# A change to a kernel

A Trainium2 kernel in raw Bass. Each change is traced through the code before it is run; then its result is given, and at the end why.

## The inputs

From the reference program:

~~~python
D_MODEL = 2048
BATCH = 1
SEQ = 256
DEPTH = 1
HEAD_DIM = 128
N_HEADS_DSA = 8
N_HEADS_MOBA = 8
KV_LATENT = 256
IDX_HEADS = 16
IDX_DIM = 64
DSA_TOPK_MAX = 256
MOBA_BLOCK = 256
MOBA_TOPK_MAX = 3
N_MEM = 256
N_HEADS_MEM = 4
D_FF = -(-8 * D_MODEL // (3 * 256)) * 256
ATTN_Q_BLOCK = 128
MOBA_Q_BLOCK = 64
DSA_WIDTH = N_HEADS_DSA * HEAD_DIM
MOBA_WIDTH = N_HEADS_MOBA * HEAD_DIM
MEM_WIDTH = N_HEADS_MEM * HEAD_DIM
SPLIT_SIZES = (DSA_WIDTH, KV_LATENT, IDX_HEADS * IDX_DIM, IDX_DIM, IDX_HEADS,
               MOBA_WIDTH, MOBA_WIDTH, MOBA_WIDTH, D_MODEL, D_MODEL)
IN_WIDTH = sum(SPLIT_SIZES)
ALPHA = (2.0 * DEPTH) ** 0.25
BETA = (8.0 * DEPTH) ** -0.25
LN_EPS = 1e-5
CHUNK = 64
Q_BLOCK = 128
N_HEADS = 4
BRANCH_W = N_HEADS * HEAD_DIM
N_BRANCH = 3
LEFT_CHUNKS = 8
BAND = (LEFT_CHUNKS + 1) * CHUNK
MAX_REL = 128
N_REL = 2 * MAX_REL + 1
QKVG_COLS = N_BRANCH * 4 * BRANCH_W
IN_COLS = QKVG_COLS + N_HEADS + N_BRANCH * D_MODEL
EPS = 1e-6
NEG = -1e30
def setup_inputs(seed=0):
    out = dict(first_inputs(seed))
    for name, value in second_inputs(seed + 1).items():
        if name != "x":
            out[name + "_2"] = value
    return out
def setup_inputs(seed=0):
    import zlib
    import numpy as np
    out = dict(_drawn_inputs(seed))
    spreads = {}
    factors = {'b_gate': 8.0,
     'kv_norm_g': 8.0,
     'idx_k_norm_g': 8.0,
     'idx_k_norm_b': 8.0,
     'norm_g_2': 7.067,
     'b_f_2': 64.0,
     'b_gate_2': 8.0,
     'qk_norm_g_2': 8.0}
    for name, (base, spread) in spreads.items():
        noise = np.random.default_rng([zlib.crc32(name.encode()), seed]).standard_normal(out[name].shape)
        drawn = base * np.exp(spread * noise) if base else spread * noise
        out[name] = __import__('jax').numpy.asarray(drawn.astype(out[name].dtype))
    for name, factor in factors.items():
        out[name] = (out[name] * factor).astype(out[name].dtype)
    return out
~~~

## The kernel

This version passes the check below. Parts that the changes do not touch are left out, as marked.

~~~python
from contextlib import ExitStack, contextmanager
import concourse.bass as bass
from concourse import mybir
F32 = mybir.dt.float32
F32R = mybir.dt.float32r
ACT = mybir.ActivationFunctionType
ALU = mybir.AluOpType
AX = mybir.AxisListType
ds = bass.ds
P = 128
S = 256
R = S // P
D = 2048
KT = D // P
HD = 128
NB = 512
GK = 2
SLOTS = 4
AHEAD = 2
H_DSA, H_MOBA, H_MEM, H_B2 = 8, 8, 4, 4
# ... lines 21 to 23 left out
BR_W = H_B2 * HD
# ... lines 25 to 27 left out
SCALE = HD ** -0.5
# ... lines 29 to 35 left out
C_LAT = C_QDSA + H_DSA * HD
# ... lines 37 to 39 left out
C_VM = C_QM + 2 * H_MOBA * HD
C_GA = C_VM + H_MOBA * HD
# ... lines 42 to 52 left out
TOKENS = {
    "pe": ("s_done", "t_done", "x_done", "o_done"),
    "act": ("x_ready", "pt_ready", "idx_read"),
    "dve": ("s_read", "o_free", "relu_used"),
# ... lines 57 to 59 left out
        self.engine, self.per, self.local, self.loop_at = engine, per, {}, None
        self.base = {name: 1 for names in TOKENS.values() for name in names}
    def value(self, name, back=0):
        fixed = self.base.get(name, 0) + self.local.get(name, 0) - back
        if self.loop_at is None:
            return fixed
        i, key = self.loop_at
        step = self.per.get((key, name), 0)
        assert fixed > 0 or step == 0 or self.per.get("counting"), (key, name, fixed)
        return fixed + i * step if step else fixed
    def next(self, name, n=1):
        self.local[name] = self.local.get(name, 0) + n
        return self.value(name)
# ... lines 73 to 94 left out
def two_blocks(nc, a, out, per):
    ctx = ExitStack()
    with ctx:
        def sb(name, shape, dt=F32):
            return ctx.enter_context(nc.sbuf_tensor("b_" + name, shape, dt))
        sems = {}
        def sem(name):
            if name not in sems:
                sems[name] = ctx.enter_context(nc.semaphore("s_" + name))
            return sems[name]
# ... lines 105 to 111 left out
        ident = sb("ident", [P, P])
# ... lines 113 to 116 left out
        nat = sb("nat", [P, R, NB])
        logits = sb("logits", [P, 2, NB])
        probs_t = sb("probs_t", [P, NB])
        aux_a = sb("aux_a", [P, NB])
        aux_b = sb("aux_b", [P, NB])
        q_st = sb("q_st", [P, S])
        v_st = sb("v_st", [P, R, HD])
# ... lines 124 to 126 left out
        logf = sb("logf", [P, R, H_B2])
        f_a = sb("f_a", [P, R, H_B2])
        f_b = sb("f_b", [P, R, H_B2])
        c_q = sb("c_q", [P, R, H_B2])
        stats = sb("stats", [P, R, 4, 6])
        mv = sb("mv", [P, R, 2])
        sd = sb("sd", [P, R * 4])
        rstd = sb("rstd", [P, R * 4])
# ... lines 135 to 140 stand in the diff
            with ExitStack() as own:
                return [own.enter_context(nc.sbuf_tensor("b_" + n, s, t)) for n, s, t in shapes]
        (qi_st, relu_s, score, lat_nat, lat_t, kidx2, kidx_t, w_uk_st, w_uv_st, bias_d, bias_m, w_idx, kv_g,
         ik_g, ik_b) = shared(
            ("qi_st", [P, 2, S], F32),
            ("relu_s", [P, CW], F32),
            ("score", [P, CW], F32),
            ("lat_nat", [P, R, LAT], F32),
# ... lines 149 to 152 left out
            ("w_uv_st", [P, 2, HD], F32),
# ... lines 154 to 168 left out
        (qkm_t, vm, qi_t, qd_t, oh, ol, gate_a) = shared(
            ("qkm_t", [P, 2 * H_MOBA, S], F32), ("vm", [P, R, H_MOBA * HD], F32),
# ... lines 171 to 174 left out
        (mem_nat, mem_hi, mem_lo, kmem_t, vmem) = shared(
            ("mem_nat", [P, R, D], F32), ("mem_hi", [P, KT, S], F32R), ("mem_lo", [P, KT, S], F32R),
            ("kmem_t", [P, H_MEM, S], F32), ("vmem", [P, R, H_MEM * HD], F32))
        (qmem_t, om_h, om_l) = shared(
            ("qmem_t", [P, H_MEM, S], F32), ("om_h", [P, H_MEM, S], F32R), ("om_l", [P, H_MEM, S], F32R))
        (ff_h, ff_l) = shared(("ff_h", [P, 4 * 4, S], F32R), ("ff_l", [P, 4 * 4, S], F32R))
        (q2_t, k2_t, v2, s2_t, y_h, y_l, gate2, merged2) = shared(
            ("q2_t", [P, H_B2, S], F32), ("k2_t", [P, H_B2, S], F32), ("v2", [P, R, BR_W], F32),
            ("s2_t", [P, H_B2, S], F32), ("y_h", [P, H_B2, S], F32R), ("y_l", [P, H_B2, S], F32R),
            ("gate2", [P, R, D], F32), ("merged2", [P, R, D], F32))
# ... lines 185 to 190 stand in the diff
            return x.rearrange("p a n -> p (a n)")
        def width(g):
            return NB if not isinstance(g, int) or g >= KT // GK else FIRST_W
        @block.sync
        def _(sp):
            c = Counts("sp", per)
            def group(w, row, col, n=NB):
                slot = c.local.get("g", 0) + (c.base.get("g", 0))
# ... lines 199 to 202 left out
                for at, width_, to in ((col, n, 0),) if n == NB else ((C_LAT, LAT, 0), (C_KIDX, KIDX_W, LAT)):
                    src = w[row:row + GK * P, ds(at, width_)].rearrange("(t p) n -> p t n", p=P)
                    sp.dma_start(stage[:, slot, :, to:to + width_], src).then_inc(sem(f"landed{slot}"), 16)
# ... lines 206 to 258 left out
        def _(pool):
            c = Counts("pool", per)
            def load(dst, src, name, **how):
                pool.dma_start(dst, src, **how).then_inc(sem(name), 16)
            def rows(v):
                return v.partition_broadcast(P)
            pool.memset(ident[:, :], 0.0).then_inc(sem("pool_step"), 1)
            pool.wait_ge(sem("pool_step"), c.next("pool_step"))
            pool.affine_select(out=ident[:, :], in_=ident[:, :], compare_op=ALU.not_equal, fill=1.0,
                               base=0, pattern=[[-1, P]], channel_multiplier=1).then_inc(sem("ident"), 1)
# ... lines 269 to 320 left out
            with c.loop(pool, "dsa", H_DSA - 1) as i:
# ... lines 322 to 324 left out
                pool.wait_ge(sem("o_done"), c.next("o_done"))
                load(w_uv_st[:, :, :], a["w_uv"][ds((i + 1) * LAT, LAT), :].rearrange("(t p) n -> p t n", p=P),
                     "uv")
            def stage_heads(name, n, q_src, v_src):
                with c.loop(pool, name, n) as i:
                    pool.wait_ge(sem("s_done"), i + c.at(name + "s"))
                    pool.tensor_copy(q_st[:, :], flat(q_src[:, ds(i, 1), :])).then_inc(sem("q_staged"), 1)
                    pool.wait_ge(sem("o_done"), i + c.at(name + "o"))
                    pool.tensor_copy(v_st[:, :, :], v_src[:, :, ds(i * HD, HD)]).then_inc(sem("v_staged"), 1)
# ... lines 334 to 362 left out
            for m in range(3):
                pool.wait_ge(sem("norm_ready"), m + 1)
                for n in (2, 3):
# ... lines 366 to 371 left out
                    for r in range(R):
                        x = x_res[:, r, cols]
                        pool.wait_ge(sem("pool_step"), c.value("pool_step", 1))
                        pool.tensor_tensor(x, x, vec_a[:, cols], ALU.mult).then_inc(sem("pool_step"), 1)
# ... lines 376 to 388 left out
            for n in range(3):
# ... lines 390 to 395 left out
                if n == 0:
                    pool.wait_ge(sem("s_read"), c.at("forget"))
                    for h in range(H_B2):
                        for lo, hi in TILE_COLS:
                            src = bass.AP(tensor=ext.tensor, offset=ext.offset + h * (2 * S - 1) + P,
# ... lines 401 to 406 left out
        def _(pe):
            c = Counts("pe", per)
            mm, T = nc.tensor.matmul, nc.tensor.transpose
# ... lines 410 to 480 left out
            def scores(pairs):
                pe.wait_ge(sem("s_read"), c.value("s_read"))
# ... lines 483 to 488 left out
            def turn_probs():
                pe.wait_ge(sem("p_ready"), c.next("p_ready"))
                pe.wait_ge(sem("pt_ready"), c.value("pt_ready"))
                for j in range(3):
                    ins = T(ps[:, PT, j * P:(j + 1) * P], logits[:, 0, j * P:(j + 1) * P], ident[:, :])
                ins.then_inc(sem("t_done"), 1)
# ... lines 495 to 498 left out
            def outputs():
                pe.wait_ge(sem("pt_ready"), c.value("pt_ready"))
                pe.wait_ge(sem("o_free"), c.value("o_free"))
                pe.wait_ge(sem("v_staged"), c.next("v_staged"))
                weigh(OT, 0, v_st[:, 0, :], v_st[:, 1, :]).then_inc(sem("o_done"), 1)
# ... lines 504 to 506 left out
            pe.wait_ge(sem("ident"), 1)
# ... lines 508 to 518 left out
            T(ps[:, TP, S:S + P], kidx2[:, 0, :], ident[:, :]).then_inc(sem("tp_done"), 1)
            for r in range(R):
                for ct in range(2):
                    ins = T(ps[:, TP + 1, ct * S + r * P:ct * S + (r + 1) * P],
                            lat_nat[:, r, ct * P:(ct + 1) * P], ident[:, :])
# ... lines 524 to 528 left out
            with c.loop(pe, "qk_m", 4):
                pe.wait_ge(sem("qi_staged"), c.next("qi_staged"))
                def index_head(j):
# ... lines 532 to 536 left out
                    for t, (lo, hi) in enumerate(TILE_COLS):
                        ins = mm(ps[:, AUX, lo:hi], qi_st[half, n // 2, t * P:(t + 1) * P],
# ... lines 539 to 546 left out
            with c.loop(pe, "dsa", 4) as i:
                def query_latent(h):
                    pe.wait_ge(sem("uk"), c.next("uk", 16))
                    pe.wait_ge(sem("x_ready"), c.value("x_ready"))
                    for ct in range(2):
                        ins = mm(ps[:, AUX, ct * S:(ct + 1) * S], w_uk_st[:, ct * P:(ct + 1) * P],
# ... lines 553 to 555 left out
                def lat_scores():
                    pe.wait_ge(sem("x_ready"), c.value("x_ready"))
                    scores([(aux_a[:, ct * S:(ct + 1) * S], lambda n, ct=ct: lat_t[:, ct, 0:n])
                            for ct in range(2)])
                def lat_outputs():
                    pe.wait_ge(sem("pt_ready"), c.value("pt_ready"))
                    pe.wait_ge(sem("x_ready"), c.value("x_ready"))
                    for ct in range(2):
                        ins = weigh(AUX, ct * S, lat_nat[:, 0, ct * P:(ct + 1) * P],
# ... lines 565 to 567 left out
                def value_up():
                    pe.wait_ge(sem("uv"), c.next("uv", 16))
                    pe.wait_ge(sem("x_ready"), c.value("x_ready"))
                    pe.wait_ge(sem("o_free"), c.value("o_free"))
                    for ct in range(2):
                        ins = mm(ps[:, OT, 0:S], w_uv_st[:, ct, :], aux_b[:, ct * S:(ct + 1) * S],
                                 start=ct == 0, stop=ct == 1)
                    ins.then_inc(sem("o_done"), 1)
                    c.next("o_free")
# ... lines 577 to 596 left out
            pe.wait_ge(sem("o_free"), c.value("o_free"))
# ... lines 598 to 618 left out
            pe.wait_ge(sem("o_free"), c.value("o_free"))
# ... lines 620 to 625 left out
            with c.loop(pe, "w_out", 3):
                weights()
            pe.wait_ge(sem("mem"), 16)
            feed_weights(mem_nat, lambda t: None, hi=mem_hi, lo=mem_lo)
            turn(left)
            weights(hi=mem_hi, lo=mem_lo)
            feed_weights(x_res, normed(0))
            turn(left)
# ... lines 634 to 662 stand in the diff
            for b in range(4):
                weights(kts=4, hi=om_h, lo=om_l)
            def turn_last(j):
                if j == 0:
                    turn(left)
            for f0, nf in FFN_PARTS:
                if f0 == 0:
                    feed_weights(x_res, normed(1))
# ... lines 671 to 685 left out
            def forget_logits(j):
# ... lines 687 to 689 left out
                for kt in range(KT):
                    for x in (x_hi, x_lo):
                        ins = mm(ps[0:2 * H_B2, AUX, 0:S], wf2[:, kt, :], x[:, kt, :],
                                 start=kt == 0 and x is x_hi, stop=kt == KT - 1 and x is x_lo)
                ins.then_inc(sem("f_done"), 1)
            for n in range(3):
                def turn_at_3(j):
                    if j == 3:
                        turn(nat_ready)
                    if n == 0 and j == 4:
                        pe.wait_ge(sem("f_nat"), 1)
                        for r in range(R):
                            ins = T(ps[:, AUX, S + r * 8:S + (r + 1) * 8], f_t[:, r * P:(r + 1) * P],
                                    ident[0:2 * H_B2, 0:2 * H_B2])
# ... lines 704 to 707 left out
                def forget_at(j):
                    if n == 0 and j == 0:
                        pe.wait_ge(sem("logf_ready"), 1)
                        mm(ps[:, AUX, 0:4], upto[:, 0, 0:P], logf[:, 0, :], start=True, stop=True)
                        mm(ps[:, AUX, 4:8], upto[:, 0, P:S], logf[:, 0, :], start=True, stop=False)
                        mm(ps[:, AUX, 4:8], upto[:, 1, P:S], logf[:, 1, :], start=False, stop=True)\
                            .then_inc(sem("f_done"), 1)
                    if n == 0 and j % 2 == 1:
                        pe.wait_ge(sem("ck_in"), c.next("ck_in"))
                        for t in range(R):
                            ins = mm(ps[:, AUX, 0:S], ones[:, :], aux_a[:, t * S:(t + 1) * S],
# ... lines 719 to 733 left out
                with c.loop(pe, f"branch{n}", 4) as i:
# ... lines 735 to 742 left out
                    def stick(j):
                        if j == 0:
                            pe.wait_ge(sem("q_staged"), c.next("q_staged"))
                            pe.wait_ge(sem("s_read"), c.value("s_read"))
                            for t, (lo, hi) in enumerate(((0, S), (S, CW))):
                                ins = mm(ps[:, SC, lo:hi], q_st[:, t * P:(t + 1) * P],
                                         q2_t[:, ds(i, 1), t * P:S], start=True, stop=True)
                            ins.then_inc(sem("s_done"), 1)
                            c.next("s_read")
                        if j == 3:
                            pe.wait_ge(sem("p_ready"), c.next("p_ready"))
                            mm(ps[:, PT, 0:S], lower[:, :], aux_b[:, 0:S], start=True, stop=False)
                            mm(ps[:, PT, P:S], ones[:, :], aux_b[:, S:CW], start=False, stop=True)
                            mm(ps[:, PT, S:CW], lower[:, :], aux_b[:, S:CW], start=True, stop=True)\
                                .then_inc(sem("t_done"), 1)
                            c.next("pt_ready")
# ... lines 759 to 761 left out
                pe.wait_ge(sem("o_free"), c.value("o_free"))
# ... lines 763 to 772 left out
        def _(act):
# ... lines 774 to 801 left out
            def evac(dst, func=ACT.Copy, nat_free=True, scale=None):
                for r in range(R):
# ... lines 804 to 807 left out
                    act.activation(dst(r), ps[:, ACC + r, :], func, scale=by).then_inc(sem(f"tile_out{r}"), 1)
# ... lines 809 to 815 left out
            def hi_batch(dst, t, scale=None):
# ... lines 817 to 819 left out
                else:
                    for k in range(2):
                        ins = act.activation(dst[:, k, :], ps[:, TP + t % 2, k * S:(k + 1) * S], ACT.Identity,
                                             scale=scale[:, 2 * t + k:2 * t + k + 1])
# ... lines 824 to 839 left out
            def exps():
                act.wait_ge(sem("nmax"), c.next("nmax"))
                c.next("s_read")
                for t, (lo, hi) in enumerate(TILE_COLS):
                    ins = act.activation(logits[:, 0, lo:hi], logits[:, 0, lo:hi], ACT.Exp,
                                         bias=nmax[:, t:t + 1], accum_out=rsum[:, t:t + 1])
                ins.then_inc(sem("exp_done"), 1)
            def probs_out(used):
                act.wait_ge(sem("t_done"), c.next("t_done"))
                act.wait_ge(sem(used), c.value(used))
                act.activation(probs_t[:, 0:CW], ps[:, PT, 0:CW], ACT.Copy).then_inc(sem("pt_ready"), 1)
            def out_hi(dst):
                act.wait_ge(sem("o_done"), c.next("o_done"))
                act.activation(dst, ps[:, OT, 0:S], ACT.Copy).then_inc(sem("oh_done"), 1)
# ... lines 854 to 870 left out
            with c.loop(act, "qk_m", 4):
                def index_head(j):
                    if j % 2:
                        act.wait_ge(sem("idx_done"), c.next("idx_done"))
                        act.wait_ge(sem("relu_used"), c.value("relu_used"))
                        act.activation(relu_s[:, :], ps[:, AUX, 0:CW], ACT.Relu).then_inc(sem("idx_read"), 1)
# ... lines 877 to 884 left out
            with c.loop(act, "dsa", 4) as i:
                def aux_out(dst, used):
                    act.wait_ge(sem("x_done"), c.next("x_done"))
                    act.wait_ge(sem(used), c.value(used))
                    act.activation(dst[:, :], ps[:, AUX, :], ACT.Copy).then_inc(sem("x_ready"), 1)
                def dsa(j):
                    if j in (0, 2):
                        aux_out(aux_a, "s_done")
# ... lines 893 to 897 left out
                    elif j == 4:
                        aux_out(aux_b, "o_done")
                        c.next("s_done")
                        exps()
                    elif j == 5:
                        out_hi(flat(oh[:, ds(i * 2, 1), :]))
                    elif j == 6:
                        probs_out("x_done")
                    elif j == 7:
                        aux_out(aux_b, "o_done")
                        out_hi(flat(oh[:, ds(i * 2 + 1, 1), :]))
# ... lines 909 to 920 left out
            with c.loop(act, "moba", 4) as i:
                def moba(j):
                    if j in (0, 3):
                        if j == 3:
                            out_hi(flat(oh[:, ds(i * 2, 1), :]))
                        exps()
                    if j in (2, 5):
                        probs_out("o_done")
                    if j == 6:
                        out_hi(flat(oh[:, ds(i * 2 + 1, 1), :]))
# ... lines 931 to 940 left out
            c.next("tp_done", 2)
            def ln_root(j):
                if j == 0:
                    root(sd[:, 0:R])
            weights(hook=ln_root)
            evac(lambda r: vmem[:, r, :])
            feed_weights(x_hi)
            to_nat()
# ... lines 949 to 969 stand in the diff
            root(sd[:, 0:R])
            def hidden(feeding=False, hook=None):
                if feeding:
                    feed_weights(x_hi)
                else:
                    weights(hook=hook)
                evac(lambda r: silu_g[:, r, :], ACT.Silu, nat_free=False)
# ... lines 977 to 996 left out
            act.activation(wf2[:, :, 0:H_B2], wf[:, :, :], ACT.Copy).then_inc(sem("wf_hi"), 1)
            def squares(j):
# ... lines 999 to 1005 left out
                if n == 0:
                    act.wait_ge(sem("t_done"), c.value("t_done"))
                for r in range(R):
                    ins = act.activation(logits[:, r, :], x_res[:, r, n * NB:(n + 1) * NB], ACT.Square,
                                         accum_out=ssq[:, r * 4 + n:r * 4 + n + 1])
                    ins.then_inc(sem("squares"), 1)
                    act.wait_ge(sem("squares"), c.next("squares"))
            def log1p_exp(x, src, count):
                act.wait_ge(sem(count), c.next(count))
                act.activation(x, src, ACT.Abs).then_inc(sem("act_step"), 1)
                act.wait_ge(sem("act_step"), c.next("act_step"))
                act.activation(x, x, ACT.Exp, scale=-1.0).then_inc(sem("act_step"), 1)
                act.wait_ge(sem("act_step"), c.next("act_step"))
                act.activation(x, x, ACT.Ln, bias=1.0).then_inc(sem("ln_done"), 1)
            for n in range(3):
# ... lines 1021 to 1043 left out
                evac(lambda r: v2[:, r, :], ACT.Identity, nat_free=False, scale=rms)
                tiles = c.value("tile_out1")
                with c.loop(act, f"branch{n}", 4) as i:
                    def soft(j):
                        if j == 0:
                            exps()
                        if j == 3:
                            probs_out("o_done")
                    def stick(j):
                        if j == 0:
                            log1p_exp(aux_b[:, 0:CW], logits[:, 1, 0:CW], "s_read")
                        if j == 3:
                            c.next("t_done")
                            act.wait_ge(sem("nmax"), c.next("nmax"))
                            act.wait_ge(sem("o_done"), c.value("o_done"))
                            act.activation(probs_t[:, 0:CW], logits[:, 0, 0:CW], ACT.Exp)\
                               .then_inc(sem("pt_ready"), 1)
                    def both(j):
                        (soft if n < 2 else stick)(j)
                        if j == 5:
                            c.next("o_done")
                            act.wait_ge(sem("y_ready"), c.next("y_ready"))
                            act.activation(flat(y_h[:, ds(i, 1), :]), aux_a[:, 0:S], ACT.Copy)\
                               .then_inc(sem("oh_done"), 1)
# ... lines 1068 to 1083 left out
        def _(dve):
            c = Counts("dve", per)
            def split():
# ... lines 1087 to 1092 left out
                dve.tensor_tensor(w_lo[:, slot, :, 0:n], stage[:, slot, :, 0:n],
                                  w_hi[:, slot, :, 0:n].bitcast(F32), ALU.subtract).then_inc(sem("lo_done"), 1)
# ... lines 1095 to 1112 left out
            def heads_in(dst, scale=None):
                for t in range(2):
                    dve.wait_ge(sem("tp_done"), c.next("tp_done"))
                    src = ps[:, TP + t, :].rearrange("p (k s) -> p k s", k=2)
# ... lines 1117 to 1147 left out
            def inverse_root(x, n, mean, eps):
                dve.tensor_scalar(sd[:, 0:n], x, mean, eps, ALU.mult, ALU.add).then_inc(sem("var"), 1)
                dve.wait_ge(sem("root"), c.next("root"))
                dve.reciprocal(rstd[:, 0:n], sd[:, 0:n]).then_inc(sem("dve_step"), 1)
                dve.wait_ge(sem("dve_step"), c.next("dve_step"))
            def logits_in(bias, op=ALU.add):
                dve.wait_ge(sem("s_done"), c.next("s_done"))
                dve.wait_ge(sem("t_done"), c.value("t_done"))
                dve.scalar_tensor_tensor(out=logits[:, 0, 0:CW], in0=ps[:, SC, 0:CW], scalar=SCALE,
                                         in1=bias, op0=ALU.mult, op1=op).then_inc(sem("s_read"), 1)
                dve.wait_ge(sem("s_read"), c.next("s_read"))
                for t, (lo, hi) in enumerate(TILE_COLS):
                    ins = dve.tensor_reduce(nmax[:, t:t + 1], logits[:, 0, lo:hi], AX.X, ALU.max)
                ins.then_inc(sem("dve_step"), 1)
                dve.wait_ge(sem("dve_step"), c.next("dve_step"))
                dve.tensor_scalar(nmax[:, :], nmax[:, :], -1.0, None, ALU.mult).then_inc(sem("nmax"), 1)
            def normalise(tiles, x, ready=("exp_done",)):
                dve.wait_ge(sem(ready[0]), c.next(ready[0]))
                dve.reciprocal(rinv[:, :], rsum[:, :]).then_inc(sem("dve_step"), 1)
                dve.wait_ge(sem("dve_step"), c.next("dve_step"))
                for t, (lo, hi) in enumerate(tiles):
                    ins = dve.tensor_scalar(x[:, lo:hi], x[:, lo:hi], rinv[:, t:t + 1], None, ALU.mult)
                ins.then_inc(sem("p_ready"), 1)
# ... lines 1171 to 1173 left out
            def out_lo(hi, lo):
                dve.wait_ge(sem("oh_done"), c.next("oh_done"))
                c.next("o_done")
                dve.tensor_tensor(lo, ps[:, OT, 0:S], hi.bitcast(F32), ALU.subtract).then_inc(sem("o_free"), 1)
            def gates_in(gate, vec, i, by=None):
                for r in range(R):
                    tile_done(r)
                    out_, bias = gate[:, r, ds(i * NB, NB)], vec[:, ds(i * NB, NB)]
# ... lines 1182 to 1197 left out
            def residual(i, alpha, stat):
                cols = ds(i * NB, NB)
                for r in range(R):
                    tile_done(r)
                    x = x_res[:, r, cols]
                    dve.scalar_tensor_tensor(out=x, in0=x, scalar=alpha, in1=ps[:, ACC + r, :],
                                             op0=ALU.mult, op1=ALU.add).then_inc(sem(f"tile_out{r}"), 1)
# ... lines 1205 to 1207 left out
                        dve.bn_stats(flat(stats[:, r, ds(i, 1), :]), x_res[:, r, cols]).then_inc(sem("dve_step"), 1)
                        dve.wait_ge(sem("dve_step"), c.next("dve_step"))
            def centre(cols):
                for r in range(R):
                    x = x_res[:, r, cols]
                    dve.scalar_tensor_tensor(out=x, in0=x, scalar=mv[:, r, 0:1], in1=vec_a[:, cols],
                                             op0=ALU.subtract, op1=ALU.mult).then_inc(sem("dve_step"), 1)
# ... lines 1215 to 1218 left out
                    dve.wait_ge(sem("dve_step"), c.value("dve_step", 1 - r))
# ... lines 1220 to 1222 left out
            def norm_root(vecs):
                for r in range(R):
                    dve.bn_aggr(mv[:, r, :], flat(stats[:, r, :, :])).then_inc(sem("dve_step"), 1)
                    dve.wait_ge(sem("dve_step"), c.next("dve_step"))
# ... lines 1227 to 1231 left out
                dve.reciprocal(rstd[:, 0:R], sd[:, 0:R]).then_inc(sem("norm_ready"), 1)
# ... lines 1233 to 1252 left out
                dve.bn_stats(stats[:, r, 0, :], kidx2[:, r, 0:IDX_D]).then_inc(sem("dve_step"), 1)
                dve.wait_ge(sem("dve_step"), c.next("dve_step"))
                dve.bn_aggr(mv[:, r, :], stats[:, r, 0, :]).then_inc(sem("dve_step"), 1)
                dve.wait_ge(sem("dve_step"), c.next("dve_step"))
            inverse_root(mv[:, :, 1], R, 1.0, LN_EPS)
            dve.wait_ge(sem("small"), 48)
            for r in range(R):
                x = kidx2[:, r, 0:IDX_D]
                dve.scalar_tensor_tensor(out=x, in0=x, scalar=mv[:, r, 0:1], in1=ik_g[:, :],
                                         op0=ALU.subtract, op1=ALU.mult).then_inc(sem("dve_step"), 1)
                dve.wait_ge(sem("dve_step"), c.next("dve_step"))
                dve.scalar_tensor_tensor(out=x, in0=x, scalar=rstd[:, r:r + 1], in1=ik_b[:, :],
                                         op0=ALU.mult, op1=ALU.add).then_inc(sem("dve_step"), 1)
                dve.wait_ge(sem("dve_step"), c.next("dve_step"))
                ins = dve.tensor_copy(kidx2[:, r, IDX_D:2 * IDX_D], x)
            ins.then_inc(sem("nat_ready"), 1)
            for r in range(R):
                dve.tensor_tensor(aux_a[:, 0:LAT], lat_nat[:, r, :], lat_nat[:, r, :], ALU.mult)\
                    .then_inc(sem("dve_step"), 1)
                dve.wait_ge(sem("dve_step"), c.next("dve_step"))
                dve.tensor_reduce(ssq[:, r:r + 1], aux_a[:, 0:LAT], AX.X, ALU.add).then_inc(sem("dve_step"), 1)
                dve.wait_ge(sem("dve_step"), c.next("dve_step"))
            inverse_root(ssq[:, 0:R], R, 1.0 / LAT, LN_EPS)
            for r in range(R):
                ins = dve.scalar_tensor_tensor(out=lat_nat[:, r, :], in0=lat_nat[:, r, :],
                                               scalar=rstd[:, r:r + 1], in1=kv_g[:, :],
                                               op0=ALU.mult, op1=ALU.mult)
# ... lines 1280 to 1287 left out
            dve.tensor_copy(kidx_t[:, :], ps[:, TP, 0:S]).then_inc(sem("tp_free"), 1)
            dve.wait_ge(sem("tp_done"), c.next("tp_done"))
            dve.tensor_copy(lat_t[:, :, :], ps[:, TP + 1, :].rearrange("p (k s) -> p k s", k=2))\
# ... lines 1291 to 1297 left out
            with c.loop(dve, "qk_m", 4) as i:
                def index_head(j):
# ... lines 1300 to 1302 left out
                    for t, (lo, hi) in enumerate(TILE_COLS):
                        ins = dve.scalar_tensor_tensor(
                            out=score[:, lo:hi], in0=relu_s[:, lo:hi],
                            scalar=flat(w_idx[:, t:t + 1, ds(i * 4 + j // 2, 1)]),
                            in1=score[:, lo:hi], op0=ALU.mult, op1=ALU.add)
# ... lines 1308 to 1315 left out
                    dve.max(best8[:, :], score[:, lo:hi]).then_inc(sem("dve_step"), 1)
                    dve.wait_ge(sem("dve_step"), c.next("dve_step"))
                    dve.match_replace(out=score[:, lo:hi], in_to_replace=best8[:, :],
                                      in_values=score[:, lo:hi], imm_value=TAKEN).then_inc(sem("dve_step"), 1)
                    dve.wait_ge(sem("dve_step"), c.next("dve_step"))
            dve.tensor_tensor(score[:, :], score[:, :], causal[:, :], ALU.add).then_inc(sem("dve_step"), 1)
            dve.wait_ge(sem("dve_step"), c.next("dve_step"))
# ... lines 1323 to 1325 left out
            dve.tensor_scalar(score[:, :], score[:, :], TAKEN / 2, NEG, ALU.is_gt, ALU.mult)\
                .then_inc(sem("dve_step"), 1)
            dve.wait_ge(sem("dve_step"), c.next("dve_step"))
            dve.tensor_tensor(bias_d[:, :], bias_m[:, :], score[:, :], ALU.add).then_inc(sem("dve_step"), 1)
            dve.wait_ge(sem("dve_step"), c.next("dve_step"))
            dve.wait_ge(sem("vec"), 32)
            with c.loop(dve, "dsa", 4) as i:
                def dsa(j):
                    if j == 0:
                        dve.tensor_scalar(bias_d[:, :], bias_d[:, :], 0.5, None, ALU.mult).then_inc(sem("dve_step"), 1)
                        dve.wait_ge(sem("dve_step"), c.next("dve_step"))
                    if j in (1, 4):
                        softmax(bias_d[:, :])
                    if j in (3, 6):
                        c.next("t_done")
                    if j == 3:
                        dve.tensor_scalar(bias_d[:, :], bias_d[:, :], 0.5, None, ALU.mult).then_inc(sem("dve_step"), 1)
                        dve.wait_ge(sem("dve_step"), c.next("dve_step"))
                    if j == 5:
                        out_lo(flat(oh[:, ds(i * 2, 1), :]), flat(ol[:, ds(i * 2, 1), :]))
                    if j == 7:
                        gates_in(gate_a, vec_a, i)
                        out_lo(flat(oh[:, ds(i * 2 + 1, 1), :]), flat(ol[:, ds(i * 2 + 1, 1), :]))
# ... lines 1349 to 1354 left out
            with c.loop(dve, "moba", 4) as i:
                def moba(j):
                    if j in (0, 3):
                        if j == 3:
                            out_lo(flat(oh[:, ds(i * 2, 1), :]), flat(ol[:, ds(i * 2, 1), :]))
                        dve.tensor_scalar(bias_m[:, :], bias_m[:, :], 0.5, None, ALU.mult).then_inc(sem("dve_step"), 1)
                        dve.wait_ge(sem("dve_step"), c.next("dve_step"))
                        softmax(bias_m[:, :])
                    if j in (2, 5):
                        c.next("t_done")
                    if j == 6:
                        out_lo(flat(oh[:, ds(i * 2 + 1, 1), :]), flat(ol[:, ds(i * 2 + 1, 1), :]))
# ... lines 1367 to 1383 left out
            heads_in(lambda t: kmem_t[:, 2 * t:2 * t + 2, :])
            def norm_in(j):
                if j == 0:
                    norm_root(64)
                if 1 <= j <= 4:
                    norm_chunk(j - 1)
            weights(hook=norm_in)
            skip_block()
# ... lines 1392 to 1411 stand in the diff
            norm_root(96)
            def hidden(feeding=False, hook=None):
                if feeding:
                    feed_weights(x_hi, x_lo, norm=norm_chunk)
                else:
                    weights(hook=hook)
                skip_block()
                weights()
                for r in range(R):
# ... lines 1421 to 1424 left out
                    dve.tensor_tensor(nat[:, r, :], ps[:, ACC + r, :], silu_g[:, r, :], ALU.mult)\
# ... lines 1426 to 1449 left out
            dve.tensor_tensor(wf2[:, :, H_B2:], wf[:, :, :], wf2[:, :, 0:H_B2].bitcast(F32), ALU.subtract)\
               .then_inc(sem("wf_split"), 1)
            def head_norm(j):
                if n == 2 or j != 0:
                    return
                for r in range(R):
                    dve.wait_ge(sem(f"tile_out{r}"), c.value(f"tile_out{r}"))
                    dve.tensor_tensor(aux_b[:, :], nat[:, r, :], nat[:, r, :], ALU.mult).then_inc(sem("dve_step"), 1)
                    dve.wait_ge(sem("dve_step"), c.next("dve_step"))
                    dve.tensor_reduce(ssq[:, r * 4:(r + 1) * 4],
                                      aux_b[:, :].rearrange("p (h d) -> p h d", h=4), AX.X, ALU.add)\
                        .then_inc(sem("dve_step"), 1)
                    dve.wait_ge(sem("dve_step"), c.next("dve_step"))
                inverse_root(ssq[:, :], 2 * 4, 1.0 / HD, EPS)
                for r in range(R):
                    x = nat[:, r, :].rearrange("p (h d) -> p h d", h=4)
                    by = rstd[:, r * 4:(r + 1) * 4].unsqueeze(2).to_broadcast([P, 4, HD])
                    ins = dve.tensor_tensor(x, x, by, ALU.mult)
                ins.then_inc(sem("nat_ready"), 1)
            for n in range(3):
                if n == 0:
                    feed_weights(x_hi, x_lo, g_col, norm_chunk)
                    dve.wait_ge(sem("squares"), 8)
                    dve.tensor_reduce(mv[:, :, 0], ssq[:, :].rearrange("p (r n) -> p r n", r=R), AX.X, ALU.add)\
                       .then_inc(sem("dve_step"), 1)
                    dve.wait_ge(sem("dve_step"), c.next("dve_step"))
                    dve.tensor_scalar(rms[:, :], mv[:, :, 0], 1.0 / D, EPS, ALU.mult, ALU.add)\
                       .then_inc(sem("var"), 1)
                    dve.wait_ge(sem("root"), c.next("root"))
                    dve.reciprocal(rms[:, :], rms[:, :]).then_inc(sem("rms_ready"), 1)
# ... lines 1480 to 1482 left out
                def k_hook(j):
# ... lines 1484 to 1487 left out
                    if n == 0 and j == 2:
                        dve.wait_ge(sem("f_done"), c.next("f_done"))
                        dve.tensor_copy(f_t[:, :], ps[0:2 * H_B2, AUX, 0:S]).then_inc(sem("f_nat"), 1)
                    if n == 0 and j == 5:
                        dve.wait_ge(sem("f_done"), c.next("f_done"))
                        for part, rest in ((0, bf_v), (1, f_a)):
                            for r in range(R):
                                z = ps[:, AUX, S + r * 8 + part * H_B2:S + r * 8 + (part + 1) * H_B2]
                                more = rest[:, :] if part == 0 else rest[:, r, :]
                                dve.scalar_tensor_tensor(out=f_a[:, r, :], in0=z, scalar=rms[:, r:r + 1], in1=more,
                                                         op0=ALU.mult, op1=ALU.add).then_inc(sem("az"), 1)
                            dve.wait_ge(sem("az"), 2 * (part + 1))
                        dve.wait_ge(sem("ln_done"), c.next("ln_done"))
                        dve.scalar_tensor_tensor(out=logf[:, :, :], in0=f_a[:, :, :], scalar=0.0, in1=f_b[:, :, :],
                                                 op0=ALU.min, op1=ALU.subtract).then_inc(sem("logf_ready"), 1)
# ... lines 1503 to 1511 left out
                def v_hook(j):
                    if n == 0:
                        h = j // 2
                        if j == 0:
                            dve.wait_ge(sem("f_done"), c.next("f_done"))
                            dve.tensor_copy(c_q[:, :, :],
                                            ps[:, AUX, 0:8].rearrange("p (r h) -> p r h", r=R))\
                                .then_inc(sem("dve_step"), 1)
                            dve.wait_ge(sem("dve_step"), c.next("dve_step"))
                        if j % 2 == 0:
                            for t in range(R):
                                ins = dve.tensor_scalar(aux_a[:, t * S:(t + 1) * S], upto[:, t, :],
# ... lines 1524 to 1532 left out
                            ins.then_inc(sem("dve_step"), 1)
                            dve.wait_ge(sem("dve_step"), c.next("dve_step"))
                    if j == 3:
                        heads_in(lambda t: s2_t[:, 2 * t:2 * t + 2, :])
                    if n == 1 and j >= 4:
                        h = j - 4
                        if h == 0:
                            dve.wait_ge(sem("rel"), 16 * 8)
                            dve.wait_ge(sem("t_done"), c.value("t_done"))
                        for lo, hi in TILE_COLS:
                            ins = dve.tensor_copy(logits[:, 0, lo:hi], bias4[:, h, lo:hi][:, ::-1])
                        ins.then_inc(sem("dve_step"), 1)
                        dve.wait_ge(sem("dve_step"), c.next("dve_step"))
                        dve.tensor_copy(bias4[:, h, :], logits[:, 0, 0:CW]).then_inc(sem("dve_step"), 1)
                        dve.wait_ge(sem("dve_step"), c.next("dve_step"))
                        for _, hi in TILE_COLS:
                            ins = dve.memset(bias4[0:CHUNK, h, hi - CHUNK:hi], NEG)
                        ins.then_inc(sem("dve_step"), 1)
                        dve.wait_ge(sem("dve_step"), c.next("dve_step"))
# ... lines 1552 to 1562 left out
                with c.loop(dve, f"branch{n}", 4) as i:
# ... lines 1564 to 1568 left out
                    def stick(j):
                        if j == 0:
                            dve.wait_ge(sem("s_done"), c.next("s_done"))
                            dve.wait_ge(sem("t_done"), c.value("t_done"))
                            dve.tensor_scalar(logits[:, 1, 0:CW], ps[:, SC, 0:CW], SCALE, None, ALU.mult)\
                                .then_inc(sem("s_read"), 1)
                            dve.wait_ge(sem("s_read"), c.next("s_read"))
# ... lines 1576 to 1578 left out
                                .then_inc(sem("dve_step"), 1)
                            dve.wait_ge(sem("dve_step"), c.next("dve_step"))
                            dve.tensor_tensor(aux_b[:, 0:CW], aux_b[:, 0:CW], strict_t[:, :], ALU.add)\
                                .then_inc(sem("dve_step"), 1)
                            dve.wait_ge(sem("dve_step"), c.next("dve_step"))
                            dve.tensor_scalar(aux_b[:, 0:CW], aux_b[:, 0:CW], 0.0, None, ALU.max)\
                                .then_inc(sem("p_ready"), 1)
                            dve.wait_ge(sem("p_ready"), c.next("p_ready"))
                            dve.tensor_tensor(logits[:, 1, 0:CW], logits[:, 1, 0:CW], strict_t[:, :],
                                              ALU.add).then_inc(sem("dve_step"), 1)
                            dve.wait_ge(sem("dve_step"), c.next("dve_step"))
                        if j == 3:
                            dve.wait_ge(sem("t_done"), c.next("t_done"))
                            dve.tensor_tensor(logits[:, 0, 0:CW], logits[:, 1, 0:CW], ps[:, PT, 0:CW],
                                              ALU.subtract).then_inc(sem("nmax"), 1)
                            c.next("pt_ready")
                    def both(j):
                        (soft if n < 2 else stick)(j)
                        if j == 5:
                            dve.wait_ge(sem("o_done"), c.next("o_done"))
                            dve.tensor_tensor(aux_a[:, 0:S], ps[:, OT, 0:S], flat(s2_t[:, ds(i, 1), :]),
                                              ALU.mult).then_inc(sem("y_ready"), 1)
                            dve.wait_ge(sem("y_ready"), c.next("y_ready"))
                            dve.wait_ge(sem("oh_done"), c.next("oh_done"))
                            dve.tensor_tensor(flat(y_l[:, ds(i, 1), :]), aux_a[:, 0:S],
                                              flat(y_h[:, ds(i, 1), :]).bitcast(F32), ALU.subtract)\
                               .then_inc(sem("o_free"), 1)
# ... lines 1606 to 1653 left out
~~~

## The check

Each version is built for the chip and then run in the instruction-level simulator with its race detector on. The run must end, and the outputs must be finite and agree with the reference within bounds. A version can fail by a data race, a semaphore race, a deadlock, NaN or inf, wrong values, a read of memory that it has not written, or a refusal by the build. The simulator fills memory that was never written with NaN and refuses most reads of bytes that still belong to an earlier tile.

## Change 1, to the kernel above

~~~diff
--- before.py
+++ after.py
@@ -135,6 +135,9 @@
         ssq = sb("ssq", [P, R * 4])
         rms = sb("rms", [P, R])
         nmax = sb("nmax", [P, R])
+        mem_max = sb("mem_max", [P, H_MEM, R])
+        mem_sum = sb("mem_sum", [P, H_MEM, R])
+        mem_inv = sb("mem_inv", [P, H_MEM, R])
         rsum = sb("rsum", [P, R])
         rinv = sb("rinv", [P, R])
         def shared(*shapes):
@@ -185,6 +188,10 @@
         x_in = gate_a
         ps = ctx.enter_context(nc.psum_tensor("b_ps", [P, 8, NB], F32))
         ACC, TP, SC, AUX, PT, OT = 0, 2, 4, 5, 6, 7
+        MEM_SC, MEM_PT = (ACC, ACC + 1, SC, AUX), (PT, TP, TP + 1, PT)
+        mem_exp = (logits[:, 0, :], logits[:, 1, :], nat[:, 0, :], nat[:, 1, :])
+        mem_pt = (probs_t, aux_a, probs_t, aux_a)
+        mem_out = [ps[:, OT, (h % 2) * S:(h % 2 + 1) * S] for h in range(H_MEM)]
         ext = nc.dram_tensor("rel_ext", [H_B2, 2 * S - 1], F32).ap()
         block = ctx.enter_context(nc.Block())
         def flat(x):
@@ -634,29 +641,29 @@
             pe.wait_ge(sem("tp_free"), c.value("tp_free"))
             for r in range(R):
                 pe.wait_ge(sem(f"tile_out{r}"), c.value(f"tile_out{r}"))
-            def mem_scores(h):
-                pe.wait_ge(sem("s_read"), c.value("s_read", 1))
-                for r in range(R):
-                    ins = mm(ps[:, SC + h % 2, r * S:(r + 1) * S], qmem_t[:, h, r * P:(r + 1) * P],
+            pe.wait_ge(sem("s_read"), c.value("s_read"))
+            for h in range(H_MEM):
+                for r in range(R):
+                    ins = mm(ps[:, MEM_SC[h], r * S:(r + 1) * S], qmem_t[:, h, r * P:(r + 1) * P],
                              kmem_t[:, h, :], start=True, stop=True)
                 ins.then_inc(sem("s_done"), 1)
                 c.next("s_read")
-            mem_scores(0)
+            def mem_turn(h):
+                pe.wait_ge(sem("p_ready"), c.next("p_ready"))
+                for kt in range(2):
+                    for r in range(R):
+                        ins = T(ps[:, MEM_PT[h], kt * S + r * P:kt * S + (r + 1) * P],
+                                mem_exp[h][:, r * S + kt * P:r * S + (kt + 1) * P], ident[:, :])
+                ins.then_inc(sem("t_done"), 1)
+            mem_turn(0)
             for h in range(H_MEM):
                 if h + 1 < H_MEM:
-                    mem_scores(h + 1)
-                pe.wait_ge(sem("p_ready"), c.next("p_ready"))
-                pe.wait_ge(sem("pt_ready"), c.value("pt_ready"))
+                    mem_turn(h + 1)
+                pe.wait_ge(sem("pt_ready"), c.next("pt_ready"))
+                pe.wait_ge(sem("o_free"), c.value("o_free", 1))
                 for kt in range(2):
-                    for r in range(R):
-                        ins = T(ps[:, PT, kt * S + r * P:kt * S + (r + 1) * P],
-                                logits[:, h % 2, r * S + kt * P:r * S + (kt + 1) * P], ident[:, :])
-                ins.then_inc(sem("t_done"), 1)
-                pe.wait_ge(sem("pt_ready"), c.next("pt_ready"))
-                pe.wait_ge(sem("o_free"), c.value("o_free"))
-                for kt in range(2):
-                    ins = mm(ps[:, OT, 0:S], vmem[:, kt, h * HD:(h + 1) * HD],
-                             probs_t[:, kt * S:(kt + 1) * S], start=kt == 0, stop=kt == 1)
+                    ins = mm(mem_out[h], vmem[:, kt, h * HD:(h + 1) * HD],
+                             mem_pt[h][:, kt * S:(kt + 1) * S], start=kt == 0, stop=kt == 1)
                 ins.then_inc(sem("o_done"), 1)
                 c.next("o_free")
             pe.wait_ge(sem("o_free"), c.value("o_free"))
@@ -949,21 +956,23 @@
             c.next("tp_done", 2)
             def mem_exps(h):
                 act.wait_ge(sem("nmax"), c.next("nmax"))
-                act.wait_ge(sem("t_done"), c.value("t_done"))
-                for r in range(R):
-                    ins = act.activation(logits[:, h % 2, r * S:(r + 1) * S],
-                                         ps[:, SC + h % 2, r * S:(r + 1) * S], ACT.Exp, scale=SCALE,
-                                         bias=nmax[:, r:r + 1], accum_out=rsum[:, r:r + 1])
+                for r in range(R):
+                    ins = act.activation(mem_exp[h][:, r * S:(r + 1) * S],
+                                         ps[:, MEM_SC[h], r * S:(r + 1) * S], ACT.Exp, scale=SCALE,
+                                         bias=mem_max[:, h, r:r + 1], accum_out=mem_sum[:, h, r:r + 1])
                 ins.then_inc(sem("s_read"), 1)
                 c.next("s_read")
-            mem_exps(0)
-            for h in range(H_MEM):
-                if h + 1 < H_MEM:
-                    mem_exps(h + 1)
+            def mem_probs(h):
                 act.wait_ge(sem("t_done"), c.next("t_done"))
-                act.wait_ge(sem("o_done"), c.value("o_done"))
-                act.activation(probs_t[:, :], ps[:, PT, :], ACT.Copy).then_inc(sem("pt_ready"), 1)
-                out_hi(om_h[:, h, :])
+                act.activation(mem_pt[h][:, :], ps[:, MEM_PT[h], :], ACT.Copy).then_inc(sem("pt_ready"), 1)
+            def mem_upper(h):
+                act.wait_ge(sem("o_done"), c.next("o_done"))
+                act.activation(om_h[:, h, :], mem_out[h], ACT.Copy).then_inc(sem("oh_done"), 1)
+            act.wait_ge(sem("t_done"), c.value("t_done"))
+            for piece, h in ((mem_exps, 0), (mem_exps, 1), (mem_exps, 2), (mem_probs, 0), (mem_exps, 3),
+                             (mem_probs, 1), (mem_upper, 0), (mem_probs, 2), (mem_upper, 1), (mem_probs, 3),
+                             (mem_upper, 2), (mem_upper, 3)):
+                piece(h)
             for b in range(4):
                 weights(kts=4)
                 skip_block()
@@ -1392,20 +1401,31 @@
             feed_weights(x_hi, x_lo)
             skip_block()
             heads_in(lambda t: qmem_t[:, 2 * t:2 * t + 2, :])
-            def mem_max(h):
+            def mem_maxima(h):
                 dve.wait_ge(sem("s_done"), c.next("s_done"))
-                dve.wait_ge(sem("s_read"), c.value("s_read"))
-                src = ps[:, SC + h % 2, :].rearrange("p (r k) -> p r k", r=R)
-                dve.tensor_reduce(nmax[:, :], src, AX.X, ALU.max).then_inc(sem("dve_step"), 1)
+                src = ps[:, MEM_SC[h], :].rearrange("p (r k) -> p r k", r=R)
+                dve.tensor_reduce(mem_max[:, h, :], src, AX.X, ALU.max).then_inc(sem("dve_step"), 1)
                 dve.wait_ge(sem("dve_step"), c.next("dve_step"))
-                dve.tensor_scalar(nmax[:, :], nmax[:, :], -SCALE, None, ALU.mult).then_inc(sem("nmax"), 1)
-            mem_max(0)
-            for h in range(H_MEM):
-                normalise(((0, S), (S, 2 * S)), logits[:, h % 2, :], ("s_read",))
-                if h + 1 < H_MEM:
-                    mem_max(h + 1)
+                dve.tensor_scalar(mem_max[:, h, :], mem_max[:, h, :], -SCALE, None, ALU.mult)\
+                    .then_inc(sem("nmax"), 1)
+            def mem_norm(h):
+                dve.wait_ge(sem("s_read"), c.next("s_read"))
+                dve.reciprocal(mem_inv[:, h, :], mem_sum[:, h, :]).then_inc(sem("dve_step"), 1)
+                dve.wait_ge(sem("dve_step"), c.next("dve_step"))
+                for r in range(R):
+                    x = mem_exp[h][:, r * S:(r + 1) * S]
+                    ins = dve.tensor_scalar(x, x, mem_inv[:, h, r:r + 1], None, ALU.mult)
+                ins.then_inc(sem("p_ready"), 1)
                 c.next("t_done")
-                out_lo(om_h[:, h, :], om_l[:, h, :])
+            def mem_rest(h):
+                dve.wait_ge(sem("oh_done"), c.next("oh_done"))
+                c.next("o_done")
+                dve.tensor_tensor(om_l[:, h, :], mem_out[h], om_h[:, h, :].bitcast(F32), ALU.subtract)\
+                   .then_inc(sem("o_free"), 1)
+            for piece, h in ((mem_maxima, 0), (mem_maxima, 1), (mem_norm, 0), (mem_maxima, 2), (mem_norm, 1),
+                             (mem_maxima, 3), (mem_norm, 2), (mem_norm, 3), (mem_rest, 0), (mem_rest, 1),
+                             (mem_rest, 2), (mem_rest, 3)):
+                piece(h)
             for b in range(4):
                 weights(kts=4)
                 residual(b, ALPHA, True)
~~~

### Trace

1. The diff, hunk by hunk.
- Hunk 1: three new SBUF tensors `mem_max`, `mem_sum`, `mem_inv`, each [128, 4, 2] fp32.
- Hunk 2: bank maps `MEM_SC` = (0, 1, 4, 5) and `MEM_PT` = (6, 2, 3, 6). `mem_exp` = logits halves, then nat halves. `mem_pt` = probs_t, aux_a, probs_t, aux_a. `mem_out[h]` = bank 7 (`OT`), columns 0:256 for even h and 256:512 for odd h.
- Hunk 3 (PE): all four score groups come first. `mem_turn` has no `pt_ready` wait. The output matmul waits on `c.value("o_free", 1)` instead of `c.value("o_free")`.
- Hunk 4 (ACT): `mem_exps`, `mem_probs` (without the `o_done` wait) and `mem_upper`, in a fixed order.
- Hunk 5 (DVE): `mem_maxima`, `mem_norm`, `mem_rest`, in a fixed order.

2. Notation and counts. Each count is given relative to its value at entry to the section; +k means k increments inside it.
- PE order: S0 S1 S2 S3, T0, T1, O0, T2, O1, T3, O2, O3.
- ACT order: E0 E1 E2 P0 E3 P1 U0 P2 U1 P3 U2 U3.
- DVE order: M0 M1 N0 M2 N1 M3 N2 N3 R0 R1 R2 R3.
- Each engine still calls `c.next` four times on each name it advanced before. PE: s_read, p_ready, pt_ready, o_free. ACT: nmax, s_read, t_done, o_done. DVE: s_done, s_read, t_done, o_done, oh_done, and eight dve_step. The counts for later sections are unchanged.

3. Can the waits cycle?
- Mh needs s_done +(h+1), and S0 to S3 wait on nothing inside the section.
- Eh needs Mh. N0 needs E0 (s_read +1). M2 follows N0, so E2 can run.
- P0 needs T0, which needs N0. E3 needs M3, which follows N1, which needs E1.
- P1 needs T1, which needs N1. O0 needs P0. U0 needs O0.
- T2 needs N2. P2 needs T2. O1 needs P1 and o_free +0.
- T3 needs N3, which needs E3.
- O2 needs P2 and o_free +1 (R0, after N3 and U0). O3 needs P3 and o_free +2 (R1, after U1).
- Every wait points at work that can complete, so there is no cycle.

4. Score banks 0, 1, 4, 5. Are they free, and do two engines meet there?
- Banks 0 and 1 are covered by `pe.wait_ge(sem(f"tile_out{r}"), ...)`. Bank 4 is covered by `c.value("s_read")`.
- Bank 5 was already used by the old `SC + h % 2` for h = 1. Its earlier readers lie in the DSA phase, many waits upstream.
- Each head has its own bank. Mh reads it after `s_done`. Eh reads it after `nmax`, and `nmax` follows the reduce through `dve_step`. The DVE and ACT reads of one bank are therefore ordered.
- Two `start=True` matmuls share a bank, but neither accumulates, so clearing the bits costs nothing.

5. `mem_max`, `mem_sum`, `mem_inv`. The reduce writes `mem_max[:, h, :]` before Eh reads it. `accum_out` writes `mem_sum[:, h, r]` before Nh waits on s_read +(h+1). The reciprocal writes `mem_inv` ahead of a `dve_step` wait. All operands are fp32 SBUF and legal. The growth is 96 bytes per partition before padding.

6. `nat` as an exp buffer. E2 and E3 overwrite `nat`, which PE transposed into TP for `qmem_t`. The chain is `tp_done`, then DVE `heads_in`, then M2, then `nmax`, then E2. The PE transposes themselves are in left-out lines. On the printed chain, the read of `nat` finishes before the write.

7. Transpose banks. T1 and T2 write banks 2 and 3, which are freed by `pe.wait_ge(sem("tp_free"), ...)`. T3 rewrites bank 6, which P0 read. PE waited for pt_ready +1 before O0 and for +2 before O1, both ahead of T3, so this closes. T0 against an earlier reader of bank 6 is closed by the MoBA `outputs()` wait on `pt_ready`.

8. `mem_pt` reuse, with the `o_done` wait removed from the copy.
- P2 overwrites `probs_t`, which O0 read. U0 stands before P2 on ACT and waits for o_done +1.
- P3 overwrites `aux_a`, which O1 read. U1 waits for o_done +2 before it.
- Both close through the `mem_upper` waits.

9. Bank 7: which engines can be in it at once? The Trainium skill, "PSUM — Partial Sum Buffer", states that two engines on the same bank and quadrant collide even on disjoint columns, reads against reads included, and that the guard must be by bank. All accesses here span 128 partitions of bank 7. The `o_free` wait on PE runs as follows, since `c.next("o_free")` comes after each head:
- h=0: value −1, met.
- h=1: value +0, met at entry.
- h=2: value +1 (R0).
- h=3: value +2 (R1).

10. O1 against U0.
- O1 writes bank 7, columns 256:512, after `pt_ready` +2 (P1) and o_free +0.
- U0 reads bank 7, columns 0:256: `act.activation(om_h[:, h, :], mem_out[h], ACT.Copy)` after o_done +1.
- U0 is the ACT instruction right after P1. P1's increment releases O1 while ACT moves on to U0.
- Is there another wait between them? PE's only other wait ahead of O1 is p_ready +3 (N2) before T2. N2 depends on E2, not on U0.
- PE never waits on `oh_done`, and the first `o_free` it needs after U0 is for O2. U0 does not wait for o_done +2.
- So a PE write and an ACT read of bank 7 have no order on any schedule, and both start from the same event, P1. The old code waited for `c.value("o_free")`, which kept PE out of the bank until `out_lo` had finished.

11. Further pairs on bank 7.
- R0 (DVE read, columns 0:256) waits only for oh_done +1. It is unordered against O1 (PE write) and against U1 (ACT read of 256:512, after o_done +2).
- O2 (after R0) is unordered against U1 and R1.
- O3 (after R1) is unordered against U2 and R2.
- Byte by byte the accesses are ordered: O2 waits for R0 on the same columns, and O3 waits for R1. O1's `start=True` clears bits only, and O0's group has already ended. The values would be right if the bank rule did not apply.

12. After the section. `pe.wait_ge(sem("o_free"), c.value("o_free"))` needs +4. R3 follows U3, which follows P3 and every E on ACT. Banks 0 to 7 and `nat` are quiet before the next weight blocks. Later ACT writes to `nat` follow the PE transposes through the `t_done` +4 wait in P3.

13. Weighing. The counts balance, no deadlock appears, every new buffer is written before it is read, and byte-level hazards are closed. The fault that remains is bank 7, shared by two heads and guarded only by address. O1 against U0 is met first; it is unordered on every schedule and likely to overlap in time. The pairs in step 11 come later. The Trainium skill does not say whether the simulator's detector flags unordered same-bank accesses on disjoint columns, so a pass stays possible. The forecast is a PSUM bank conflict reported as a data race.

Verdict before the run: it fails with a data race (chance of passing: 22 in 100).

### Result

The version failed with a data race.

~~~text
PsumBankConflict: PSUM bank conflict (core 0): PE WRITE(b_ps) and the earlier Activation READ(b_ps) both use PSUM bank 7, partitions 0-31, and nothing orders them: the earlier instruction is Activation instruction #418 and engine PE is only synchronized with Activation instructions through #417.
Prior Instruction I-10243 : ACT Activation wait:S[s_o_done]>=18 out=[dt.float32r@b_om_h_set:[[1024, 128], [1, 256]]] in=[dt.float32@b_ps_set+3584:[[4096, 128], [1, 256]], 0, 1, 0] func=ActivationFunctionType.Copy  update:S[s_oh_done]++1
Current Instruction I-4579 :  PE Matmult wait:S[s_o_free]>=17 out=[dt.float32@b_ps_set+3840:[[4096, 128], [1, 256]]] in=[dt.float32@b_aux_a_set:[[512, 128], [1, 256]], dt.float32@b_vmem_set+128:[[1024, 128], [1, 128]]] start_tensor_calc=True stop_tensor_calc=False tile_size=(128, 128) tile_position=(0, 0) 
~~~

## Trying a fix

Step 10 found it: b_ps+3840 is O1's PE write (bank 7, columns 256:512, s_o_free>=17); b_ps+3584 is U0's Activation read, #418. Odd heads need another bank, which also separates step 11's pairs. ACC's score readers finish before T0.

~~~diff
--- before.py
+++ after.py
@@ -192,5 +192,5 @@
         mem_exp = (logits[:, 0, :], logits[:, 1, :], nat[:, 0, :], nat[:, 1, :])
         mem_pt = (probs_t, aux_a, probs_t, aux_a)
-        mem_out = [ps[:, OT, (h % 2) * S:(h % 2 + 1) * S] for h in range(H_MEM)]
+        mem_out = [ps[:, (OT, ACC)[h % 2], 0:S] for h in range(H_MEM)]
         ext = nc.dram_tensor("rel_ext", [H_B2, 2 * S - 1], F32).ap()
         block = ctx.enter_context(nc.Block())
~~~

O1 and U0 now use banks 0 and 7. O1 follows T0, N0 and E0, so both readers of score bank 0 are finished. O2 and O3 wait for R0 and R1 on their own banks, and the closing o_free wait protects bank 0 from the next weight block. No count or allocation changes. The remaining risk is a later hazard in T3, the reused buffers or left-out lines that the first stop hid. Chance of passing: 90 in 100.

The patched version passed the check.

The run confirms that the bank conflict is gone and nothing behind it fails the check; the patched version was not run on a chip. The patch cures the fault: the two heads in flight now sit in banks 7 and 0, and `c.value("o_free", 1)` keeps its overlap. It gives up no part of the change. Waiting for `c.value("o_free")` instead would also order the pair, at the cost of that overlap.

## Why change 1 failed

The rule comes from the Trainium skill, "PSUM — Partial Sum Buffer": two engines on one bank and quadrant collide even on disjoint columns. Before the change each output matmul waited for `c.value("o_free")`, so it stayed out of the bank until `out_lo`, which follows `oh_done`, had finished. On a chip, harm comes when the two accesses overlap in time: that page reports status 1004 and mostly wrong reads (not run).

The trace in hindsight. The trace reached the real cause. Steps 9 and 10 decided it: the bank rule, the `o_free` values −1, +0, +1, +2, and the pair O1 against U0. Steps 4, 6 and 7 rested partly on left-out lines: bank 5's earlier readers, the transposes of `nat`, the MoBA `pt_ready` count. The patched version keeps those accesses and the simulator raised nothing. The result settles step 13's doubt: the detector flags one bank on disjoint columns. Step 11's further pairs were not reported, as the run stopped first; the patched version lacks them, since each pair now spans banks 7 and 0.

To carry over. When a change double-buffers a matmul output in PSUM and loosens the free wait by one, compute the bank of each buffer: two column halves of one bank are still one bank, so where two engines touch its halves in the same 32-partition quadrant, their accesses must be ordered. That covers a PE write against an ACT or DVE read, and also an ACT read against a DVE read, as with R0 and U1 in step 11.
